# A change to a kernel

A Trainium2 kernel in Tile. Each change is traced through the code before it is run; then its result is given, and at the end why.

## The inputs

From the reference program:

~~~python
D_MODEL = 1024
BATCH = 1
SEQ = 512
DEPTH = 1
CHUNK = 128
RET_HEADS = 4
RET_DK = 128
RET_DV = 256
RET_QK_W = RET_HEADS * RET_DK
RET_V_W = RET_HEADS * RET_DV
SGU_GROUPS = 4
SGU_W = 1024
SGU_GW = SGU_W // SGU_GROUPS
D_FF = 2816
CONV_W = 3
ROPE_BASE = 10000.0
EPS = 1e-6
IN_SPLITS = (RET_QK_W, RET_QK_W, RET_V_W, RET_V_W, SGU_W, SGU_W, D_MODEL, D_MODEL)
IN_W = sum(IN_SPLITS)
HEAD_DIM = 64
A_HEADS = 8
A_KV_HEADS = 2
IDX_HEADS = 8
IDX_DIM = 64
TOPK_MAX = 256
B_HEADS = 8
B_KV_HEADS = 2
WINDOW = 128
Q_BLOCK = 128
D_FF_2 = 4 * D_MODEL
ROPE_THETA = 10000.0
RMS_EPS = 1e-6
LN_EPS = 1e-6
A_Q = A_HEADS * HEAD_DIM
A_KV = A_KV_HEADS * HEAD_DIM
IDX_Q = IDX_HEADS * IDX_DIM
B_Q = B_HEADS * HEAD_DIM
B_KV = B_KV_HEADS * HEAD_DIM
SPLIT_SIZES = (A_Q, A_KV, A_KV, IDX_Q, IDX_DIM, IDX_HEADS, B_Q, B_KV, B_KV, D_MODEL, D_MODEL)
D_IN = sum(SPLIT_SIZES)
_drawn_inputs = setup_inputs
def setup_inputs(seed=0):
    out = dict(first_inputs(seed))
    for name, value in second_inputs(seed + 1).items():
        if name != "x":
            out[name + "_2"] = value
    return out
def setup_inputs(seed=0):
    import zlib
    import numpy as np
    out = dict(_drawn_inputs(seed))
    spreads = {}
    factors = {'sgu_ln_b': 3.733,
     'b_spatial': 4.121,
     'conv_b': 3.042,
     'attn_norm_w_2': 8.0,
     'idx_k_norm_w_2': 8.0,
     'idx_k_norm_b_2': 8.0,
     'sinks_2': 41.012,
     'mlp_norm_w_2': 4.093,
     'final_norm_w_2': 8.05}
    for name, (base, spread) in spreads.items():
        noise = np.random.default_rng([zlib.crc32(name.encode()), seed]).standard_normal(out[name].shape)
        drawn = base * np.exp(spread * noise) if base else spread * noise
        out[name] = __import__('jax').numpy.asarray(drawn.astype(out[name].dtype))
    for name, factor in factors.items():
        out[name] = (out[name] * factor).astype(out[name].dtype)
    return out
~~~

## The kernel

This version passes the check below. Parts that the changes do not touch are left out, as marked.

~~~python
from contextlib import ExitStack
import concourse.bass as bass
import concourse.tile as tile
from concourse import mybir
from concourse._compat import with_exitstack
F32 = mybir.dt.float32
F32R = mybir.dt.float32r
AF = mybir.ActivationFunctionType
ALU = mybir.AluOpType
AX = mybir.AxisListType
PSUM = bass.MemoryType.PSUM
P = 128
T = 512
NT = 4
D = 1024
KD = 8
EPS = 1e-6
FF1 = 2816
NEG = -3.0e38
CUT = -3.2e38
GONE = -3.4e38
# ... lines 22 to 29 stand in the diff
]
COL_OFF = {}
_o = 0
for _n, _w in COLS:
    COL_OFF[_n] = _o
    _o += _w
NCOLS = _o
ROWS = [
    ("g_pre_mix", 1024), ("g_post_mix", 1024), ("g_pre_ffn", 1024), ("g_post_ffn", 1024),
    ("attn_norm_w_2", 1024), ("mlp_norm_w_2", 1024), ("final_norm_w_2", 1024), ("b_spatial", 512),
    ("idx_k_norm_w_2", 64), ("idx_k_norm_b_2", 64), ("sinks_2", 8), ("ret_decay_logit", 8),
]
ROW_OFF = {}
_o = 0
for _n, _w in ROWS:
    ROW_OFF[_n] = (_o, _w)
    _o += _w
NROWS = _o
# ... lines 48 to 76 stand in the diff
    tc: tile.TileContext,
    x_in, cols_in, rows_in, wsp_in, tabs1_in, tabs2_in,
    w_in, w_ret_o, w_sgu_o, w_out, w_up, w_down,
    w_in_2, w_branch_a_2, w_branch_b_2, w_out_2, w_up_2, w_down_2,
    out,
):
    nc = tc.nc
    ctx.enter_context(tc.manual_schedule())
# ... lines 85 to 87 left out
    big = ctx.enter_context(tc.tile_pool(name="big", bufs=13))
    wraw = ctx.enter_context(tc.tile_pool(name="wraw", bufs=NB_RAW))
    wsplit = ctx.enter_context(tc.tile_pool(name="wsplit", bufs=NB_SPLIT))
# ... lines 91 to 93 left out
    wv = Weave()
    def bigt(shape, name, dt=F32):
        return big.tile(shape, dt, tag="big", name=name)
    def tmp(shape, name, dt=F32):
        return tp.tile(shape, dt, tag="t4", name=name)
    def tmp2(shape, name, dt=F32):
        return tp2.tile(shape, dt, tag="t2", name=name)
    def ps(name="ps"):
        return pp.tile([P, 512], F32, tag="ps", name=name)
    def sm(w, name):
        return small.tile([P, 16], F32, tag="sm", name=name)[:, :w]
    def split(hi, lo, src, eng=None):
        nc.scalar.activation(hi, src, AF.Copy)
        (eng or nc.vector).tensor_tensor(lo, src, hi.bitcast(F32), ALU.subtract)
    plan = []
    def a_units(src, c0, nf):
        return [(src, 0, KD, c0 + f * P, P) for f in range(nf)]
    def b_units(src, c0, ncol=512, K=KD):
        nk = 1024 // ncol if ncol > 100 else KD
        return [(src, k0, nk, c0, ncol) for k0 in range(0, K, nk)]
    def down_units(src, K):
# ... lines 115 to 123 stand in the diff
    plan += a_units(w_in, 5120, 8)
    plan += a_units(w_ret_o, 0, 8)
    plan += down_units(w_out, KD)
    for f in range(22):
        plan += a_units(w_up, f * P, 1) + a_units(w_up, FF1 + f * P, 1)
    plan += down_units(w_down, 22)
    plan += b_units(w_in_2, 768) + b_units(w_in_2, 1280, 72)
    plan += b_units(w_in_2, 1352) + b_units(w_in_2, 1864, 256)
    plan += b_units(w_in_2, 0) + b_units(w_in_2, 512, 256)
    plan += a_units(w_in_2, 3144, 8)
    plan += [(w_branch_b_2, 0, 4, c * 256, 256) for c in range(4)]
    plan += a_units(w_in_2, 2120, 8)
    plan += [(w_branch_a_2, 0, 4, c * 256, 256) for c in range(4)]
    plan += down_units(w_out_2, KD)
    plan += a_units(w_up_2, 0, 32)
    plan += down_units(w_down_2, 32)
# ... lines 140 to 146 stand in the diff
                src, k0, nk, c0, ncol = plan[self.n_dma]
                t = wraw.tile([P, nk, ncol], F32, tag="wr", name="wr")
                nc.sync.dma_start(
                    out=t,
# ... lines 151 to 178 stand in the diff
        nc.tensor.matmul(q, lhs[1], rhs[0], start=False, stop=stop)
    class Act:
        def __init__(self, name, K):
            n = (K + 3) // 4
            self.hi = [bigt([P, 4, T], name + "h", F32R) for _ in range(n)]
            self.lo = [bigt([P, 4, T], name + "l", F32R) for _ in range(n)]
        def at(self, k, a, b):
# ... lines 186 to 207 stand in the diff
                            for k in range(K):
                                mm(q_[:, 256:], wslice(u_, k, 0, P), act.at(k, 256, T),
                                   k == 0, k == K - 1)
# ... lines 211 to 248 stand in the diff
                            wv.finish(pend[t])
                    for k in range(un[2]):
                        mm(qs[t][:, :ncol], act.at(un[1] + k, t * P, (t + 1) * P),
# ... lines 252 to 260 stand in the diff
        n = K // 2
        tail = []
        for kp in range(n):
            a = act_pair(kp)
            for c in range(2):
                u = W.take(units[2 * kp + c])
                if kp >= n - 2:
                    tail.append((kp, c, a, u))
                    continue
                for t in range(NT):
                    for k in range(2):
# ... lines 272 to 277 stand in the diff
                for kp, c_, a, u in tail:
                    if c_ != c:
                        continue
# ... lines 281 to 290 stand in the diff
    def gload(name, eng=None):
        t = gpool.tile([P, D], F32, tag="g", name="g")
        (eng or nc.gpsimd).dma_start(out=t, in_=rows(name))
        nc.vector.tensor_scalar(t, t, 32.0, None, op0=ALU.mult)
        return t
# ... lines 296 to 306 stand in the diff
    nc.scalar.activation(junk[:, 0:1], nhalf, AF.Gelu_apprx_tanh)
    x0 = [bigt([P, 2, D], "x0") for _ in range(2)]
    def load_x(t):
        nc.sync.dma_start(out=x0[t // 2][:, t % 2, :], in_=x_in[t * P:(t + 1) * P, :])
    load_x(0)
    g_pre = gload("g_pre_mix", nc.scalar)
    cols = const.tile([P, NCOLS], F32, name="cols")
    nc.scalar.dma_start(out=cols, in_=cols_in)
    load_x(1)
    W.pump(1)
    load_x(2)
    load_x(3)
    W.pump()
    wsp = const.tile([P, 512], F32, tag="wsp", name="wsp")
    nc.sync.dma_start(out=wsp, in_=wsp_in)
    tabs1 = const.tile([P, NT, 192], F32, tag="tabs", name="tabs1")
    nc.sync.dma_start(out=tabs1, in_=tabs1_in.rearrange("(t p) c -> p t c", p=P))
    dec = const.tile([P, 8], F32, name="dec")
    nc.sync.dma_start(out=dec, in_=rows("ret_decay_logit"))
    idxn = const.tile([P, 2, 64], F32, name="idxn")
    nc.sync.dma_start(out=idxn[:, 0, :], in_=rows("idx_k_norm_w_2"))
    nc.sync.dma_start(out=idxn[:, 1, :], in_=rows("idx_k_norm_b_2"))
    sinkb = const.tile([P, 8], F32, name="sinkb")
    nc.sync.dma_start(out=sinkb, in_=rows("sinks_2"))
# ... lines 331 to 336 stand in the diff
        nc.gpsimd.tensor_tensor(r, r, nhalf, ALU.pow)
        return r
    def rms(xt):
# ... lines 340 to 347 stand in the diff
        for half in range(2):
            q = ps()
            for i in range(4):
                k = half * 4 + i
                nc.tensor.transpose(q[:, i * P:(i + 1) * P], xn[:, k * P:(k + 1) * P], ident)
            sl = slice(t * P, (t + 1) * P)
            split(dst.hi[half][:, :, sl], dst.lo[half][:, :, sl], q.rearrange("p (a b) -> p a b", a=4))
    def transposes(q, src, n):
        for i in range(n):
            nc.tensor.transpose(q[:, i * P:(i + 1) * P], src[:, i * P:(i + 1) * P], ident)
    def rope(q, dst, H, hf, cos, sin, grouped=False):
        n = H * 2 * hf
        v = q[:, :n].rearrange("p (h s c) -> p h s c", h=H, s=2)
        ta, tb = tmp2([P, n], "rope"), tmp2([P, n], "rope")
        a, b = (i.rearrange("p (h s c) -> p h s c", h=H, s=2) for i in (ta, tb))
        nc.vector.tensor_tensor(a, v, cos[:, None, None, :].to_broadcast([P, H, 2, hf]), ALU.mult)
        for s in range(2):
            nc.vector.tensor_tensor(
                b[:, :, s, :], v[:, :, 1 - s, :],
                sin[:, s, :][:, None, :].to_broadcast([P, H, hf]), ALU.mult)
        if grouped:
# ... lines 369 to 382 stand in the diff
        y = tmp([P, D], "y")
        for c in range(2):
            sl = slice(c * 512, (c + 1) * 512)
# ... lines 386 to 399 stand in the diff
        st = sm(12, "bn")
        for i in range(2):
            nc.vector.bn_stats(st[:, i * 6:(i + 1) * 6], zrow(t)[:, i * 512:(i + 1) * 512])
# ... lines 403 to 413 stand in the diff
        nc.tensor.matmul(q, ones, wsp, start=True, stop=True)
        nc.scalar.activation(rb[:, 0, :], q, AF.Copy)
        sguT = Act("sgu", 8)
        state["sgu"] = sguT
        ad = tmp([P, 8, P], "ad")
        for ci in range(8):
            g = ci // 2
# ... lines 421 to 427 stand in the diff
            for n in range(NT):
                nc.tensor.matmul(
                    q[:, n * P:(n + 1) * P], zrow(n)[:, ci * P:(ci + 1) * P], wsp[:, g * P:(g + 1) * P],
                    start=True, stop=True)
            y = tmp2([P, T], "sg")
            nc.vector.scalar_tensor_tensor(
                y.rearrange("p (a b) -> p a b", a=4), q.rearrange("p (a b) -> p a b", a=4),
                col("sgu_ln_g", ci), ad[:, ci, :][:, None, :].to_broadcast([P, 4, P]),
# ... lines 436 to 449 stand in the diff
    def log_gamma():
        na = sm(8, "d1")
        nc.vector.tensor_scalar(na, dec, -1.0, None, op0=ALU.mult)
        nc.vector.tensor_tensor(na, na, dec, ALU.min)
        e = sm(8, "d2")
        nc.scalar.activation(e, na, AF.Exp)
        s = sm(8, "d3")
        nc.vector.tensor_scalar(s, e, 2.0, None, op0=ALU.add)
        nc.vector.reciprocal(s, s)
        nc.vector.tensor_tensor(s, s, e, ALU.mult)
        s2 = sm(8, "d4")
        nc.vector.tensor_tensor(s2, s, s, ALU.mult)
        p = sm(8, "d5")
# ... lines 463 to 468 left out
    def decay(hd):
        dd = tmp([P, 896], "dd")
        nc.gpsimd.iota(dd, [[1, 896]], base=-384, channel_multiplier=-1,
                       allow_small_or_imprecise_dtypes=True)
        a = tmp([P, 896], "arg")
        nc.vector.tensor_scalar(a, dd, 0.0, lg[:, 4 + hd:5 + hd], op0=ALU.min, op1=ALU.mult)
        nc.vector.tensor_scalar(dd, dd, 0.0, lg[:, hd:hd + 1], op0=ALU.max, op1=ALU.mult)
        nc.vector.tensor_tensor(a, dd, a, ALU.subtract)
        nc.scalar.activation(a, a, AF.Exp)
        return a
    qT = bigt([P, 4, T], "qT")
    def ret_rope(q, t, dst):
        tb = tmp2([P, 4, 2, 64], "rq")
        rope(q, tb, 4, 64, tabs1[:, t, 0:64], tabs1[:, t, 64:192].rearrange("p (s c) -> p s c", s=2))
        yield 1
        q2 = ps()
        transposes(q2, tb.rearrange("p h s c -> p (h s c)"), 4)
        nc.scalar.activation(
# ... lines 487 to 500 stand in the diff
                lambda t, q, c=c: nc.scalar.activation(
                    v[t // 2][:, t % 2, c * 512:(c + 1) * 512], q, AF.Copy))
    wv.finish(ropes)
    gT = [bigt([P, 4, T], "gT") for _ in range(2)]
    def gt(f):
        return gT[f // 4][:, f % 4, :]
    log_gamma()
    dense_a(a_units(w_in, 2048, 8), hT, lambda f, q: nc.scalar.activation(gt(f), q, AF.Silu))
    def retention(hd):
        U = decay(hd)
        yield 1
        sT = [tmp2([P, T], "sT") for _ in range(4)]
        for mc in range(4):
            q = ps()
            nc.tensor.matmul(q, kT[:, hd, mc * P:(mc + 1) * P], qT[:, hd, :], start=True, stop=True)
            o = 384 - 128 * mc
# ... lines 517 to 523 stand in the diff
                n = n2 * 2 + j
                for mc in range(4):
# ... lines 526 to 541 stand in the diff
                nc.tensor.transpose(q[:, n * P:(n + 1) * P], ob[n // 2][:, n % 2, c * P:(c + 1) * P], ident)
            f = hd * 2 + c
            nc.vector.tensor_tensor(gt(f), q, gt(f), ALU.mult)
    rets = [wv.spawn(retention(hd), lag=1 + 3 * hd) for hd in range(4)]
    def ev(f, q):
        s = tmp2([P, T], "sig")
        nc.scalar.activation(s, q, AF.Sigmoid)
        nc.gpsimd.tensor_tensor(m(f), m(f), s, ALU.mult)
    dense_a(a_units(w_in, 6144, 8), hT, ev)
    aT = [bigt([P, 4, T], "aT")]
    dense_a(a_units(w_in, 5120, 4), hT,
            lambda f, q: nc.scalar.activation(aT[0][:, f, :], q, AF.Sigmoid))
    wv.finish(rets)
    aT.append(bigt([P, 4, T], "aT"))
    oT_ = Act("osT", 8)
    def os_split(f):
        split(oT_.hi[f // 4][:, f % 4, :], oT_.lo[f // 4][:, f % 4, :], gt(f))
# ... lines 559 to 562 left out
    dense_a(a_units(w_in, 5120 + 512, 4), hT, ev)
    mT = Act("mT", 8)
    def ev(f, q):
# ... lines 566 to 568 left out
        split(mT.hi[f // 4][:, f % 4, :], mT.lo[f // 4][:, f % 4, :], a)
    g_post = gload("g_post_mix")
    g_ffn = gload("g_pre_ffn")
    dense_a(a_units(w_ret_o, 0, 8), oT_, ev)
    xs = [bigt([P, 2, D], "xs") for _ in range(2)]
    def xrow(t):
        return xs[t // 2][:, t % 2, :]
    for t in range(NT):
        nc.gpsimd.dma_start(out=xrow(t), in_=x_in[t * P:(t + 1) * P, :])
# ... lines 578 to 589 stand in the diff
            hid[fa] = [tmp2([P, T], "hid") for _ in range(2)]
        o = hid[fa][side]
        f = fa + 22 * side
        nc.scalar.activation(o, q, AF.Identity, bias=col("conv_b", f), scale=col("conv_w1", f))
        nc.vector.scalar_tensor_tensor(
            o[:, 1:], q[:, :T - 1], col("conv_w0", f), o[:, 1:], ALU.mult, ALU.add)
        nc.vector.scalar_tensor_tensor(
            o[:, :T - 1], q[:, 1:], col("conv_w2", f), o[:, :T - 1], ALU.mult, ALU.add)
        if side == 1:
# ... lines 599 to 621 stand in the diff
    norms = []
# ... lines 623 to 632 stand in the diff
    causal = const.tile([P, P], F32, name="causal")
    nc.gpsimd.memset(causal, 0.0)
    nc.gpsimd.affine_select(causal, causal, [[-1, P]], ALU.is_ge, NEG, 0, 1)
    band = const.tile([P, 256], F32, name="band")
    nc.gpsimd.memset(band, 0.0)
    nc.gpsimd.affine_select(band, band, [[-1, 256]], ALU.is_ge, MASKED, 128, 1)
    nc.gpsimd.affine_select(band, band, [[1, 256]], ALU.is_gt, MASKED, 0, -1)
    iqT, bqT, aqT = None, None, None
    keys = bigt([P, 4, T], "keys")
    ikT, bkT = keys[:, 0, :], keys[:, 1, :]
    vb = keys[:, 2, :].rearrange("p (t c) -> p t c", t=NT)
    wk_t = bigt([P, 2048], "work")
    work = wk_t[:, 0:1152]
    akT = wk_t[:, 1152:1664]
    iw = wk_t[:, 1664:1696].rearrange("p (t c) -> p t c", t=NT)
    va = const.tile([P, NT, P], F32, tag="wsp", name="va")
    vab = [va, vb]
    woff = [None, 0, 256, 640]
    def cs(t):
        return tabs2[:, t, 0:32], tabs2[:, t, 32:96].rearrange("p (s c) -> p s c", s=2)
    def q_rope(q, t, dst, scale, grouped):
        tb = tmp2([P, 8, 2, 32], "rq2")
        cos, sin = cs(t)
        rope(q, tb, 8, 32, cos, sin, grouped)
        yield 1
        q2 = ps()
        transposes(q2, tb.rearrange("p h s c -> p (h s c)"), 4)
        nc.scalar.activation(
            dst[:, :, t * P:(t + 1) * P], q2.rearrange("p (a b) -> p a b", a=4), AF.Copy, scale=scale)
    def kv(q, t, dst, vdst):
        nc.scalar.activation(vdst[:, t, :], q[:, P:2 * P], AF.Copy)
        tb = tmp2([P, 2, 2, 32], "rk2")
        cos, sin = cs(t)
        rope(q, tb, 2, 32, cos, sin)
        yield 1
        q2 = ps()
        transposes(q2, tb.rearrange("p h s c -> p (h s c)"), 1)
        nc.vector.tensor_copy(dst[:, t * P:(t + 1) * P], q2[:, :P])
    def ikw(q, t):
        nc.vector.tensor_scalar(iw[:, t, :], q[:, 64:72], (8.0 ** -0.5) * (64.0 ** -0.5), None, op0=ALU.mult)
        st = sm(6, "bnr")
        nc.vector.bn_stats(st, q[:, :64])
        mv = sm(2, "mvr")
        nc.vector.bn_aggr(mv, st[:, None, :])
        r = rpow(mv[:, 1:2], EPS, "rr")
        kk = tmp2([P, 5, 64], "ik")
        nc.vector.tensor_scalar(kk[:, 0, :], q[:, :64], mv[:, 0:1], r, op0=ALU.subtract, op1=ALU.mult)
# ... lines 680 to 691 left out
        yield 1
        q2 = ps()
        transposes(q2, kk[:, 3:5, :].rearrange("p a b -> p (a b)"), 1)
        nc.vector.tensor_copy(ikT[:, t * P:(t + 1) * P], q2[:, :P])
    def indexer(t):
        n = (t + 1) * P
        d = t * P
        wk = work[:, woff[t]:woff[t] + n]
        for hd in range(8):
            q = ps()
            lo = (hd % 2) * 64
            nc.tensor.matmul(q[:, :n], iqT[lo:lo + 64, hd // 2, t * P:(t + 1) * P], ikT[lo:lo + 64, :n],
                             start=True, stop=True)
            s = tmp2([P, T], "relu")
            nc.scalar.activation(s[:, :n], q[:, :n], AF.Relu)
            wt = iw[:, t, hd:hd + 1]
            if hd == 0:
                nc.vector.tensor_scalar(wk[:, :d], s[:, :d], wt, None, op0=ALU.mult)
# ... lines 710 to 723 stand in the diff
        qT, kT = ((aqT, akT), (bqT, bkT))[br]
        k0 = 0 if br == 0 else max(0, t - 1)
        nk = t + 1 - k0
        n = nk * P
        if br == 0:
            mask = band[:, P:] if t == 0 else work[:, woff[t]:woff[t] + n]
        else:
            mask = band[:, 256 - n:]
        if n > 256:
            pr = [tmp2([P, T], "pr") for _ in range(2)]
        else:
            pp_ = tmp2([P, 2, 256], "pr")
            pr = [pp_[:, i, :] for i in range(2)]
        mx = sm(2, "mx")
        for i in range(2):
            hd = 2 * j + i
            q = ps()
            lo = (hd // 4) * 64
            nc.tensor.matmul(q[:, :n], qT[lo:lo + 64, hd % 4, t * P:(t + 1) * P],
                             kT[lo:lo + 64, k0 * P:k0 * P + n], start=True, stop=True)
# ... lines 744 to 747 left out
        nm = sm(2, "nm")
        nc.vector.tensor_scalar(nm, mx, -1.0, None, op0=ALU.mult)
        sums = sm(2, "sums")
        for i in range(2):
            nc.scalar.activation(pr[i][:, :n], pr[i][:, :n], AF.Exp, bias=nm[:, i:i + 1],
                                 accum_out=sums[:, i:i + 1])
        if br == 1:
            es = sm(2, "es")
# ... lines 756 to 766 stand in the diff
            q = ps()
            for b in range(nb):
                for i in range(2):
                    s = (b * 2 + i) * P
                    nc.tensor.transpose(q[:, s:s + P], pr[i][:, (b0 + b) * P:(b0 + b + 1) * P], ident)
            o = tmp2([P, 2, 2, P], "pT")
# ... lines 773 to 793 stand in the diff
            lambda t, q: done["iq"].append(run(q_rope(q, t, iqT, 1.0, False))), halves=True, pend=norms)
    dense_b(b_units(w_in_2, 1280, 72), hT2, lambda t, q: done["ik"].append(run(ikw(q, t))))
    bqT = bigt([P, 4, T], "bqT")
    wv.finish(done["iq"])
    def index_all():
# ... lines 799 to 804 stand in the diff
            lambda t, q: done["bq"].append(run(q_rope(q, t, bqT, 0.125, True))))
    dense_b(b_units(w_in_2, 1864, 256), hT2,
            lambda t, q: done["bk"].append(run(kv(q, t, bkT, vab[1]))))
# ... lines 808 to 814 stand in the diff
            lambda t, q: done["ak"].append(run(kv(q, t, akT, vab[0]))))
    class Branch:
        def __init__(self, src):
            self.hi, self.lo = bigt([P, 4, T], "obh", F32R), bigt([P, 4, T], "obl", F32R)
            for j in range(4):
                split(self.hi[:, j, :], self.lo[:, j, :], src[:, j, :])
        def at(self, k, a, b):
            return self.hi[:, k, a:b], self.lo[:, k, a:b]
    def br_units(src):
        return [(src, 0, 4, c * 256, 256) for c in range(4)]
# ... lines 825 to 836 stand in the diff
    Ya = [bigt([P, 4, T], "Ya") for _ in range(2)]
    def ya(f):
        return Ya[f // 4][:, f % 4, :]
    dense_a(a_units(w_in_2, 2120, 8), hT2, lambda f, q: nc.scalar.activation(ya(f), q, AF.Copy))
    W.eng = nc.vector
    wv.finish([att, idx_task])
    for i in range(2):
        nc.scalar.activation(Ya[i], Ya[i], AF.Sigmoid)
    oa = Branch(oaT)
    state = {}
    def ev(f, q):
        if f % 4 == 0:
            state[f // 4] = bigt([P, 4, T], "mh", F32R), bigt([P, 4, T], "ml", F32R)
        nc.vector.tensor_tensor(ya(f), ya(f), q, ALU.mult)
        nc.gpsimd.tensor_tensor(ya(f), ya(f), y(f), ALU.add)
        h_, l_ = state[f // 4]
        split(h_[:, f % 4, :], l_[:, f % 4, :], ya(f))
    g_mlp = gload("mlp_norm_w_2")
    g_fin = gload("final_norm_w_2")
    dense_a(br_units(w_branch_a_2), oa, ev, K=4)
    def mix_pair(kp):
        h_, l_ = state[kp // 2]
        o = 2 * (kp % 2)
        return lambda k, a, b: (h_[:, o + k, a:b], l_[:, o + k, a:b])
    h3T = Act("h3T", KD)
    norms = []
    def fin(t, c, q2):
# ... lines 864 to 870 stand in the diff
        return u2[k // 4][:, k % 4, :] if k < 28 else u2[7 + k - 28]
    def relu2(f, q):
        if f < 28 and f % 4 == 0:
            u2.append(bigt([P, 4, T], "u2"))
        elif f >= 28:
            u2.append(tmp2([P, T], "u2"))
# ... lines 877 to 883 stand in the diff
        if c == 0:
            return
        r = rms(xrow(t))
        o = tmp([P, D], "o")
        nc.vector.scalar_tensor_tensor(o, xrow(t), r, g_fin, ALU.mult, ALU.mult)
        nc.sync.dma_start(out=out[t * P:(t + 1) * P, :], in_=o)
    down(w_down_2, 32, lazy(u2at, 16), fin)
_WEIGHTS = ["w_in", "w_ret_o", "w_sgu_o", "w_out", "w_up", "w_down",
            "w_in_2", "w_branch_a_2", "w_branch_b_2", "w_out_2", "w_up_2", "w_down_2"]
# ... lines 893 to 899 left out
def kernel(**inputs):
# ... lines 901 to 903 left out
    from concourse.bass_utils import run_bass_kernel_spmd as _run
# ... lines 905 to 907 left out
    rows = np.concatenate([a[n].reshape(1, -1) for n, w in ROWS], axis=1)
    wsp = a["w_spatial"].transpose(2, 0, 1).reshape(P, 512)
    feed = [("x", a["x"].reshape(T, D)), ("cols", cols), ("rows", rows), ("wsp", wsp),
            ("tabs1", _tables(128)), ("tabs2", _tables(64))]
    for n in _WEIGHTS:
        w = a[n]
        feed.append((n, w.reshape(w.shape[-2:])))
    nc = _bacc.Bacc("TRN2", target_bir_lowering=False, num_devices=1)
    arrays, args = {}, []
    for name, v in feed:
        v = np.ascontiguousarray(v)
        arrays[f"in_{name}_dram"] = v
        args.append(nc.dram_tensor(f"in_{name}_dram", v.shape, mybir.dt.from_np(v.dtype),
                                   kind="ExternalInput").ap())
    args.append(nc.dram_tensor("out_0_dram", (T, D), mybir.dt.float32, kind="ExternalOutput").ap())
# ... lines 923 to 926 left out
~~~

## The check

Each version is built for the chip and then run in the instruction-level simulator with its race detector on. The run must end, and the outputs must be finite and agree with the reference within bounds. A version can fail by a data race, a semaphore race, a deadlock, NaN or inf, wrong values, a read of memory that it has not written, or a refusal by the build. The simulator fills memory that was never written with NaN and refuses most reads of bytes that still belong to an earlier tile. Tile gives a tile its slot at its first write; tiles of one tag take their slots in the order in which the code first writes them, while other ready work may be reordered; a deadlock over slots is found when the kernel is built.

## Change 1, to the kernel above

~~~diff
--- before.py
+++ after.py
@@ -22,8 +22,9 @@
 MASKED = -1.0e30
 NB_RAW = 3
 NB_SPLIT = 5
-LEAD = 2
-SWA_PER = 2
+LEAD = 3
+SWA_EVERY = 0.8
+ATT_EVERY = 0.7
 COLS = [
     ("sgu_ln_g", 8), ("sgu_ln_b", 8),
     ("conv_w0", 44), ("conv_w1", 44), ("conv_w2", 44), ("conv_b", 44),
@@ -48,29 +49,39 @@
 class Weave:
     def __init__(self):
         self.tasks = []
+        self.cur = 1.0
+        self.inside = False
     def spawn(self, gen, lag=0):
         t = {"gen": gen, "cd": lag, "done": False}
         self.tasks.append(t)
         return t
+    def run(self, gen):
+        t = self.spawn(gen)
+        self._step(t)
+        if not self.inside:
+            t["cd"] += self.cur
+        return t
     def _step(self, t):
         try:
-            n = next(t["gen"])
-            t["cd"] = 1 if n is None else n
+            t["cd"] += next(t["gen"])
         except StopIteration:
             t["done"] = True
             self.tasks.remove(t)
-    def tick(self):
+    def tick(self, w=1.0):
+        self.inside = True
         for t in list(self.tasks):
             if t["done"]:
                 continue
-            t["cd"] -= 1
-            if t["cd"] <= 0:
+            t["cd"] -= w
+            if t["cd"] <= 1e-6:
+                t["cd"] = 0
                 self._step(t)
+        self.inside = False
     def finish(self, ts):
         if isinstance(ts, dict):
             ts = [ts]
         while any(not t["done"] for t in ts):
-            self.tick()
+            self.tick(0.5)
 @with_exitstack
 def tile_kernel(
     ctx: ExitStack,
@@ -115,9 +126,8 @@
         return [(src, k0, 2, c * 512, 512) for k0 in range(0, K, 2) for c in range(2)]
     plan += a_units(w_in, 3072, 8)
     plan += b_units(w_in, 4096) + b_units(w_in, 4608)
-    plan += b_units(w_in, 0)
+    plan += b_units(w_in, 0) + b_units(w_in, 512)
     plan += a_units(w_sgu_o, 0, 8)
-    plan += b_units(w_in, 512)
     plan += b_units(w_in, 1024) + b_units(w_in, 1536)
     plan += a_units(w_in, 2048, 8)
     plan += a_units(w_in, 6144, 8)
@@ -140,7 +150,7 @@
     class Stream:
         def __init__(self):
             self.raw, self.ready = {}, {}
-            self.n_dma = self.n_split = self.n_taken = self.n_done = 0
+            self.n_dma = self.n_hi = self.n_split = self.n_taken = self.n_done = 0
             self.eng = nc.vector
         def pump(self, limit=NB_RAW):
             while self.n_dma < len(plan) and self.n_dma - self.n_split < limit:
@@ -151,28 +161,38 @@
                     in_=src[k0 * P:(k0 + nk) * P, c0:c0 + ncol].rearrange("(k p) n -> p k n", p=P))
                 self.raw[self.n_dma] = t
                 self.n_dma += 1
-        def split_next(self, lead):
-            while (self.n_split < self.n_dma and self.n_split - self.n_done < NB_SPLIT
-                   and self.n_split < self.n_taken + lead):
-                _, _, nk, _, ncol = plan[self.n_split]
+        def flush(self):
+            while self.n_split < self.n_hi:
+                i = self.n_split
+                hi, lo = self.ready[i]
+                self.eng.tensor_tensor(lo, self.raw.pop(i), hi.bitcast(F32), ALU.subtract)
+                self.n_split += 1
+                self.pump()
+        def advance(self, lead):
+            self.flush()
+            while (self.n_hi < self.n_dma and self.n_hi - self.n_done < NB_SPLIT
+                   and self.n_hi < self.n_taken + lead):
+                _, _, nk, _, ncol = plan[self.n_hi]
                 hi = wsplit.tile([P, nk, ncol], F32R, tag="wh", name="wh")
                 lo = wsplit.tile([P, nk, ncol], F32R, tag="wl", name="wl")
-                split(hi, lo, self.raw.pop(self.n_split), self.eng)
-                self.ready[self.n_split] = (hi, lo)
-                self.n_split += 1
-                self.pump()
+                nc.scalar.activation(hi, self.raw[self.n_hi], AF.Copy)
+                self.ready[self.n_hi] = (hi, lo)
+                self.n_hi += 1
         def take(self, unit):
             assert plan[self.n_taken] == unit, (self.n_taken, plan[self.n_taken][1:], unit[1:])
             i = self.n_taken
             self.n_taken += 1
-            self.split_next(0)
+            if i >= self.n_hi:
+                self.advance(0)
+            if i >= self.n_split:
+                self.flush()
             return self.ready.pop(i)
         def done(self, n=1):
             self.n_done += n
     W = Stream()
-    def tick():
-        W.split_next(LEAD)
-        wv.tick()
+    def tick(w=1.0):
+        W.advance(LEAD)
+        wv.tick(w)
     def mm(q, lhs, rhs, start, stop):
         nc.tensor.matmul(q, lhs[0], rhs[0], start=start, stop=False)
         nc.tensor.matmul(q, lhs[0], rhs[1], start=False, stop=False)
@@ -186,22 +206,23 @@
             return self.hi[k // 4][:, k % 4, a:b], self.lo[k // 4][:, k % 4, a:b]
     def wslice(u, k, a, b):
         return u[0][:, k, a:b], u[1][:, k, a:b]
-    def dense_a(units, act, evac, cuts=(0,), K=KD, pend=None):
+    def dense_a(units, act, evac, first=0, K=KD, pend=None):
         fi = 0
-        first = cuts[0]
+        held = []
+        w = K / KD
         if pend:
             wv.finish(pend[:2])
-        held = []
         for un in units:
             u = W.take(un)
             for f in range(un[4] // P):
                 q = ps()
                 if len(held) < first:
+                    wv.cur = w / 2
                     for k in range(K):
                         mm(q[:, :256], wslice(u, k, f * P, (f + 1) * P), act.at(k, 0, 256),
                            k == 0, k == K - 1)
                     held.append((u, q))
-                    tick()
+                    tick(w / 2)
                     if len(held) == first:
                         wv.finish(pend)
                         for u_, q_ in held:
@@ -211,38 +232,27 @@
                             W.done()
                             evac(fi, q_)
                             fi += 1
-                            tick()
+                            tick(w / 2)
                     continue
+                wv.cur = w
                 for k in range(K):
                     mm(q, wslice(u, k, f * P, (f + 1) * P), act.at(k, 0, T), k == 0, k == K - 1)
                 if f == un[4] // P - 1:
                     W.done()
                 evac(fi, q)
                 fi += 1
-                tick()
+                tick(w)
     def dense_b(units, act, evac, halves=False, pend=None):
         ncol = units[0][4]
         qs = [None] * NT
-        if not halves:
+        us = []
+        groups = [(0, 1), (2, 3)] if halves else [(0, 1, 2, 3)]
+        for gi, g in enumerate(groups):
             for i, un in enumerate(units):
-                u = W.take(un)
-                for t in range(NT):
-                    if i == 0:
-                        qs[t] = ps()
-                    for k in range(un[2]):
-                        mm(qs[t][:, :ncol], act.at(un[1] + k, t * P, (t + 1) * P),
-                           wslice(u, k, 0, ncol), un[1] + k == 0, un[1] + k == KD - 1)
-                    if i == len(units) - 1:
-                        evac(t, qs[t])
-                W.done()
-                tick()
-            return
-        us = []
-        for h2 in range(2):
-            for i, un in enumerate(units):
-                if h2 == 0:
+                if gi == 0:
                     us.append(W.take(un))
-                for t in (2 * h2, 2 * h2 + 1):
+                wv.cur = len(g) * un[2] * max(ncol, 256) / 4096
+                for t in g:
                     if i == 0:
                         qs[t] = ps()
                         if pend:
@@ -252,9 +262,9 @@
                            wslice(us[i], k, 0, ncol), un[1] + k == 0, un[1] + k == KD - 1)
                     if i == len(units) - 1:
                         evac(t, qs[t])
-                if h2:
+                if gi == len(groups) - 1:
                     W.done()
-                tick()
+                tick(wv.cur)
     def down(src, K, act_pair, finish):
         units = down_units(src, K)
         q2 = [[ps(), ps()] for _ in range(NT)]
@@ -272,6 +282,7 @@
                         mm(q2[t][c], a(k, t * P, (t + 1) * P), wslice(u, k, 0, 512),
                            kp == 0 and k == 0, False)
                 W.done()
+                wv.cur = 1.0
                 tick()
         for t in range(NT):
             for c in range(2):
@@ -281,10 +292,11 @@
                     for k in range(2):
                         mm(q2[t][c], a(k, t * P, (t + 1) * P), wslice(u, k, 0, 512),
                            False, kp == n - 1 and k == 1)
+                wv.cur = 0.5
                 if t == NT - 1:
                     W.done(2)
                 finish(t, c, q2[t])
-                tick()
+                tick(0.5)
     def rows(name):
         o, w = ROW_OFF[name]
         return bass.AP(tensor=rows_in.tensor, offset=rows_in.offset + o, ap=[[0, P], [1, w]])
@@ -296,11 +308,7 @@
     def col(name, i, n=1):
         o = COL_OFF[name] + i
         return cols[:, o:o + n]
-    def run(gen, extra=1):
-        t = wv.spawn(gen)
-        wv._step(t)
-        t["cd"] += extra
-        return t
+    run = wv.run
     nhalf = const.tile([P, 1], F32, name="nhalf")
     nc.vector.memset(nhalf, -0.5)
     junk = const.tile([P, D], mybir.dt.bfloat16, name="junk")
@@ -331,6 +339,10 @@
     ident = const.tile([P, P], F32, name="ident")
     nc.gpsimd.memset(ident, 0.0)
     nc.gpsimd.affine_select(ident, ident, [[-1, P]], ALU.not_equal, 1.0, 0, 1)
+    ones = tmp2([P, P], "ones")
+    nc.vector.memset(ones, 1.0)
+    rb = tmp([P, 2, 512], "rb")
+    nc.gpsimd.dma_start(out=rb[:, 1, :], in_=rows("b_spatial"))
     def rpow(src, eps, name):
         r = sm(1, name)
         nc.gpsimd.tensor_scalar(r, src, eps, None, op0=ALU.add)
@@ -340,8 +352,9 @@
         ss = sm(1, "ss")
         nc.scalar.activation(junk, xt, AF.Square, accum_out=ss)
         return rpow(ss, D * EPS, "rstd")
-    def norm_T(t, xt, g, dst, lag=1):
+    def norm_T(t, xt, g, dst, lag=0.5):
         r = rms(xt)
+        yield lag
         xn = tmp([P, D], "xn")
         nc.vector.scalar_tensor_tensor(xn, xt, r, g, ALU.mult, ALU.mult)
         yield lag
@@ -369,14 +382,11 @@
             a, b = (i.rearrange("p (g j c) -> p g j c", g=2, j=4) for i in (ta, tb))
             dst = dst.rearrange("p (j g) s c -> p g j (s c)", g=2)
         nc.gpsimd.tensor_tensor(dst, a, b, ALU.add)
-    sums = {}
-    def post_norm(t, c, q, g):
-        if c == 0:
-            sums[t] = sm(2, "ss2")
-        ss = sums[t]
-        nc.scalar.activation(junk[:, :512], q[c], AF.Square, accum_out=ss[:, c:c + 1])
-        if c == 0:
-            return
+    def post_norm(t, q, g):
+        ss = sm(2, "ss2")
+        nc.scalar.activation(junk[:, :512], q[0], AF.Square, accum_out=ss[:, 0:1])
+        yield 99
+        nc.scalar.activation(junk[:, :512], q[1], AF.Square, accum_out=ss[:, 1:2])
         s1 = sm(1, "ss1")
         nc.gpsimd.tensor_tensor(s1, ss[:, 0:1], ss[:, 1:2], ALU.add)
         r = rpow(s1, D * EPS, "rstd2")
@@ -386,14 +396,26 @@
             nc.vector.scalar_tensor_tensor(y[:, sl], q[c], r, g[:, sl], ALU.mult, ALU.mult)
             eng = (nc.gpsimd, nc.vector)[c]
             eng.tensor_tensor(xrow(t)[:, sl], xrow(t)[:, sl], y[:, sl], ALU.add)
+        yield 0.5
+    def post_chain(norms, t, c, q, g, g_next, dst):
+        if c == 0:
+            def chain():
+                yield from post_norm(t, q, g)
+                yield from norm_T(t, xrow(t), g_next, dst)
+            norms.append(run(chain()))
+        else:
+            norms[t]["cd"] = 0
+            wv._step(norms[t])
+            norms[t]["cd"] += wv.cur
     hT = Act("hT", KD)
     norms = [run(norm_T(t, x0[t // 2][:, t % 2, :], g_pre, hT)) for t in range(NT)]
     wv.finish(norms[:2])
     uT = [bigt([P, 4, T], "uT") for _ in range(2)]
     dense_a(a_units(w_in, 3072, 8), hT,
             lambda f, q: nc.scalar.activation(uT[f // 4][:, f % 4, :], q, AF.Gelu_apprx_tanh),
-            cuts=(4,), pend=norms)
+            first=4, pend=norms)
     z = [bigt([P, 2, D], "z") for _ in range(2)]
+    znorms = []
     def zrow(t):
         return z[t // 2][:, t % 2, :]
     def z_norm(t):
@@ -403,11 +425,8 @@
         mv = sm(2, "mv")
         nc.vector.bn_aggr(mv, st.rearrange("p (a b) -> p a b", a=2))
         r = rpow(mv[:, 1:2], EPS, "rz")
+        yield 0.5
         nc.vector.tensor_scalar(zrow(t), zrow(t), mv[:, 0:1], r, op0=ALU.subtract, op1=ALU.mult)
-    ones = tmp2([P, P], "ones")
-    nc.vector.memset(ones, 1.0)
-    rb = tmp([P, 2, 512], "rb")
-    nc.gpsimd.dma_start(out=rb[:, 1, :], in_=rows("b_spatial"))
     state = {}
     def sgu():
         q = ps()
@@ -421,7 +440,8 @@
             nc.vector.scalar_tensor_tensor(
                 ad[:, ci, :], rb[:, 0, g * P:(g + 1) * P], col("sgu_ln_b", ci),
                 rb[:, 1, g * P:(g + 1) * P], ALU.mult, ALU.add)
-        yield 8
+        yield 10
+        wv.finish(znorms)
         for ci in range(8):
             g = ci // 2
             q = ps()
@@ -436,14 +456,14 @@
                 ALU.mult, ALU.add)
             nc.gpsimd.tensor_tensor(y, uT[ci // 4][:, ci % 4, :], y, ALU.mult)
             split(sguT.hi[ci // 4][:, ci % 4, :], sguT.lo[ci // 4][:, ci % 4, :], y)
-            if ci % 3 == 2:
+            if ci % 2 == 1:
                 yield 1
     sgu_task = run(sgu())
     for c in range(2):
         def ev(t, q, c=c):
             nc.scalar.activation(zrow(t)[:, c * 512:(c + 1) * 512], q, AF.Gelu_apprx_tanh)
             if c == 1:
-                z_norm(t)
+                znorms.append(run(z_norm(t)))
         dense_b(b_units(w_in, 4096 + c * 512), hT, ev)
     lg = const.tile([P, 8], F32, name="lg")
     dd = None
@@ -487,14 +507,14 @@
             dst[:, :, t * P:(t + 1) * P], q2.rearrange("p (a b) -> p a b", a=4), AF.Copy)
     ropes = []
     dense_b(b_units(w_in, 0), hT, lambda t, q: ropes.append(run(ret_rope(q, t, qT))))
+    kT = bigt([P, 4, T], "kT")
+    dense_b(b_units(w_in, 512), hT, lambda t, q: ropes.append(run(ret_rope(q, t, kT))))
     wv.finish(sgu_task)
     sguT = state["sgu"]
     M = [bigt([P, 4, T], "M") for _ in range(2)]
     def m(f):
         return M[f // 4][:, f % 4, :]
     dense_a(a_units(w_sgu_o, 0, 8), sguT, lambda f, q: nc.vector.tensor_copy(m(f), q))
-    kT = bigt([P, 4, T], "kT")
-    dense_b(b_units(w_in, 512), hT, lambda t, q: ropes.append(run(ret_rope(q, t, kT))))
     v = [bigt([P, 2, D], "v") for _ in range(2)]
     for c in range(2):
         dense_b(b_units(w_in, 1024 + c * 512), hT,
@@ -517,7 +537,7 @@
             nc.vector.scalar_tensor_tensor(
                 sT[mc], q, float(P) ** -0.5, U[:, o:o + T], ALU.mult, ALU.mult)
         yield 1
-        ob = [tmp2([P, 2, 256], "ob") for _ in range(2)]
+        qs, rs, mvs = [], [], []
         for n2 in range(2):
             q = ps()
             for j in range(2):
@@ -526,16 +546,20 @@
                     nc.tensor.matmul(
                         q[:, j * 256:(j + 1) * 256], sT[mc][:, n * P:(n + 1) * P],
                         v[mc // 2][:, mc % 2, hd * 256:(hd + 1) * 256], start=(mc == 0), stop=(mc == 3))
-            for j in range(2):
-                n = n2 * 2 + j
                 qq = q[:, j * 256:(j + 1) * 256]
                 st = sm(6, "bnr")
                 nc.vector.bn_stats(st, qq)
                 mv = sm(2, "mvr")
                 nc.vector.bn_aggr(mv, st[:, None, :])
-                r = rpow(mv[:, 1:2], EPS, "rr")
-                nc.vector.tensor_scalar(ob[n2][:, j, :], qq, mv[:, 0:1], r, op0=ALU.subtract, op1=ALU.mult)
-        yield 2
+                qs.append(qq)
+                mvs.append(mv)
+                rs.append(rpow(mv[:, 1:2], EPS, "rr"))
+        yield 1
+        ob = [tmp2([P, 2, 256], "ob") for _ in range(2)]
+        for n in range(4):
+            nc.vector.tensor_scalar(ob[n // 2][:, n % 2, :], qs[n], mvs[n][:, 0:1], rs[n],
+                                    op0=ALU.subtract, op1=ALU.mult)
+        yield 1
         for c in range(2):
             q = ps()
             for n in range(NT):
@@ -578,12 +602,25 @@
     h2T = Act("h2T", KD)
     norms = []
     def fin(t, c, q2):
-        post_norm(t, c, q2, g_post)
-        if c:
-            norms.append(run(norm_T(t, xrow(t), g_ffn, h2T, 3)))
+        post_chain(norms, t, c, q2, g_post, g_ffn, h2T)
     down(w_out, KD, lambda kp: lambda k, a, b: mT.at(2 * kp + k, a, b), fin)
+    def lazy(get, n):
+        made = {}
+        def make(kp):
+            if kp < n and kp not in made:
+                s = bigt([P, 2, 2, T], "ls", F32R)
+                for k in range(2):
+                    split(s[:, 0, k, :], s[:, 1, k, :], get(2 * kp + k))
+                made[kp] = lambda k, a, b: (s[:, 0, k, a:b], s[:, 1, k, a:b])
+        def pair(kp):
+            make(kp)
+            make(kp + 1)
+            return made[kp]
+        pair.make = make
+        return pair
     act = [bigt([P, 4, T], "act") for _ in range(6)]
     hid = {}
+    lz = lazy(lambda k: act[k // 4][:, k % 4, :], 11)
     def conv(f, q):
         fa, side = f // 2, f % 2
         if side == 0:
@@ -599,23 +636,12 @@
             a, b = hid.pop(fa)
             nc.scalar.activation(a, a, AF.Gelu_apprx_tanh)
             nc.gpsimd.tensor_tensor(act[fa // 4][:, fa % 4, :], a, b, ALU.mult)
+            if fa == 18:
+                lz.make(0)
     units = []
     for f in range(22):
         units += a_units(w_up, f * P, 1) + a_units(w_up, FF1 + f * P, 1)
-    dense_a(units, h2T, conv, cuts=(4,), pend=norms)
-    def lazy(get, n):
-        made = {}
-        def make(kp):
-            if kp < n and kp not in made:
-                s = bigt([P, 2, 2, T], "ls", F32R)
-                for k in range(2):
-                    split(s[:, 0, k, :], s[:, 1, k, :], get(2 * kp + k))
-                made[kp] = lambda k, a, b: (s[:, 0, k, a:b], s[:, 1, k, a:b])
-        def pair(kp):
-            make(kp)
-            make(kp + 1)
-            return made[kp]
-        return pair
+    dense_a(units, h2T, conv, first=4, pend=norms)
     g_post1 = gload("g_post_ffn")
     g_att = gload("attn_norm_w_2")
     state = {}
@@ -623,10 +649,8 @@
     def fin(t, c, q2):
         if t == 0 and c == 0:
             state["hT2"] = Act("hT2", KD)
-        post_norm(t, c, q2, g_post1)
-        if c:
-            norms.append(run(norm_T(t, xrow(t), g_att, state["hT2"], 3)))
-    down(w_down, 22, lazy(lambda k: act[k // 4][:, k % 4, :], 11), fin)
+        post_chain(norms, t, c, q2, g_post1, g_att, state["hT2"])
+    down(w_down, 22, lz, fin)
     hT2 = state["hT2"]
     tabs2 = const.tile([P, NT, 96], F32, tag="tabs", name="tabs2")
     nc.gpsimd.dma_start(out=tabs2, in_=tabs2_in.rearrange("(t p) c -> p t c", p=P))
@@ -710,14 +734,16 @@
                 nc.vector.scalar_tensor_tensor(wk[:, d:], s[:, d:n], wt, causal, ALU.mult, ALU.add)
             else:
                 nc.vector.scalar_tensor_tensor(wk, s[:, :n], wt, wk, ALU.mult, ALU.add)
-            if hd % 4 == 3:
-                yield 1
+            if hd % 2 == 1:
+                yield 0.5
+    def top_keys(t):
+        wk = work[:, woff[t]:woff[t] + (t + 1) * P]
         for rnd in range(16):
             m8 = sm(8, "m8")
             nc.vector.max(m8, wk)
             nc.vector.match_replace(wk, m8, wk, GONE)
-            if rnd % 4 == 3:
-                yield 1
+            if rnd % 2 == 1:
+                yield 0.5
         nc.vector.tensor_scalar(wk, wk, CUT, MASKED, op0=ALU.is_gt, op1=ALU.mult)
     def attend(br, t, j, oT):
         g = j // 2
@@ -756,11 +782,12 @@
             nc.vector.tensor_tensor(es, sinkb[:, 2 * j:2 * j + 2], nm, ALU.add)
             nc.scalar.activation(es, es, AF.Exp)
             nc.vector.tensor_tensor(sums, sums, es, ALU.add)
+        yield 0.5
         rs = sm(2, "rs")
         nc.vector.reciprocal(rs, sums)
         for i in range(2):
             nc.vector.tensor_scalar(pr[i][:, :n], pr[i][:, :n], rs[:, i:i + 1], None, op0=ALU.mult)
-        yield 1
+        yield 0.5
         pT = {}
         for b0 in range(0, nk, 2):
             nb = min(2, nk - b0)
@@ -773,21 +800,20 @@
             nc.scalar.activation(o[:, :nb].rearrange("p b i t -> p (b i t)"), q[:, :nb * 2 * P], AF.Copy)
             for b in range(nb):
                 pT[b0 + b] = o[:, b]
-        yield 1
+        yield 0.5
         q = ps()
         for i in range(2):
             for b in range(nk):
                 nc.tensor.matmul(q[i * 64:(i + 1) * 64, :P], vab[br][:, k0 + b, g * 64:(g + 1) * 64],
                                  pT[b][:, i, :], start=(b == 0), stop=(b == nk - 1))
         nc.vector.tensor_copy(oT[:, j, t * P:(t + 1) * P], q[:, :P])
-    def stagger(gens, per=1):
+    def stagger(gens, every):
         live = []
-        for i, g_ in enumerate(gens):
-            live.append(run(g_, 0))
-            if i % per == per - 1:
-                yield 1
+        for g_ in gens:
+            live.append(run(g_))
+            yield every
         while any(not t["done"] for t in live):
-            yield 1
+            yield 0.5
     done = {"iq": [], "ik": [], "bq": [], "bk": [], "aq": [], "ak": []}
     iqT = bigt([P, 4, T], "iqT")
     dense_b(b_units(w_in_2, 768), hT2,
@@ -799,6 +825,8 @@
         yield 1
         for t in range(1, NT):
             yield from indexer(t)
+        for t in range(1, NT):
+            yield from top_keys(t)
     idx_task = wv.spawn(index_all())
     W.eng = nc.gpsimd
     dense_b(b_units(w_in_2, 1352), hT2,
@@ -808,7 +836,7 @@
     obT = bigt([P, 4, T], "obT")
     aqT = bigt([P, 4, T], "aqT")
     wv.finish(done["bk"])
-    swa = wv.spawn(stagger([attend(1, t, j, obT) for t in range(NT) for j in range(4)], SWA_PER))
+    swa = wv.spawn(stagger([attend(1, t, j, obT) for t in range(NT) for j in range(4)], SWA_EVERY))
     dense_b(b_units(w_in_2, 0), hT2,
             lambda t, q: done["aq"].append(run(q_rope(q, t, aqT, 0.125, True))))
     dense_b(b_units(w_in_2, 512, 256), hT2,
@@ -825,12 +853,11 @@
     Y = [bigt([P, 4, T], "Y") for _ in range(2)]
     def y(f):
         return Y[f // 4][:, f % 4, :]
-    dense_a(a_units(w_in_2, 3144, 4), hT2, lambda f, q: nc.scalar.activation(y(f), q, AF.Copy))
+    dense_a(a_units(w_in_2, 3144, 8), hT2, lambda f, q: nc.scalar.activation(y(f), q, AF.Copy))
     wv.finish([swa] + done["aq"] + done["ak"])
     ob = Branch(obT)
     oaT = bigt([P, 4, T], "oaT")
-    att = wv.spawn(stagger([attend(0, t, j, oaT) for t in range(NT) for j in range(4)], 1))
-    dense_a(a_units(w_in_2, 3144 + 512, 4), hT2, lambda f, q: nc.scalar.activation(y(f + 4), q, AF.Copy))
+    att = wv.spawn(stagger([attend(0, t, j, oaT) for t in range(NT) for j in range(4)], ATT_EVERY))
     for i in range(2):
         nc.scalar.activation(Y[i], Y[i], AF.Sigmoid)
     dense_a(br_units(w_branch_b_2), ob, lambda f, q: nc.vector.tensor_tensor(y(f), y(f), q, ALU.mult), K=4)
@@ -864,7 +891,7 @@
         sl = slice(c * 512, (c + 1) * 512)
         nc.vector.tensor_tensor(xrow(t)[:, sl], xrow(t)[:, sl], q2[c], ALU.add)
         if c:
-            norms.append(run(norm_T(t, xrow(t), g_mlp, h3T, 2)))
+            norms.append(run(norm_T(t, xrow(t), g_mlp, h3T)))
     down(w_out_2, KD, mix_pair, fin)
     u2 = []
     def u2at(k):
@@ -877,7 +904,7 @@
         s = tmp2([P, T], "r2")
         nc.scalar.activation(s, q, AF.Relu)
         (nc.vector if f % 2 else nc.gpsimd).tensor_tensor(u2at(f), s, s, ALU.mult)
-    dense_a(a_units(w_up_2, 0, 32), h3T, relu2, cuts=(4,), pend=norms)
+    dense_a(a_units(w_up_2, 0, 32), h3T, relu2, first=4, pend=norms)
     def fin(t, c, q2):
         sl = slice(c * 512, (c + 1) * 512)
         nc.vector.tensor_tensor(xrow(t)[:, sl], xrow(t)[:, sl], q2[c], ALU.add)
~~~

### Trace

1. Hunks in order.
   - Constants: `LEAD = 3`, `SWA_EVERY`, `ATT_EVERY`.
   - `Weave`: fractional countdowns, a `run` method, an `inside` flag.
   - Plan: `b_units(w_in, 512)` moves before `w_sgu_o`.
   - `Stream`: splits into a `hi` phase and a later `flush` (tags wr, wh, wl).
   - `dense_a`, `dense_b`, `down`: weighted ticks.
   - `ones` (t2) and `rb` (t4) are made earlier.
   - `norm_T`, `post_norm`, `z_norm`: new yields, with values held in `sm`.
   - `sgu`: calls `wv.finish(znorms)` from inside a task.
   - `kT` (big) is written earlier.
   - `retention` holds two PSUM banks over a yield.
   - `lz.make(0)` runs inside `conv` (big).
   - `top_keys` runs after all indexers; `attend` gains a stage.
   - All of `Y` is written before `Branch(obT)`.

2. Stream. Can `take` miss its unit? For a new unit i, `advance(0)` flushes, which makes `n_split = n_hi = i`. `pump` keeps `n_dma` up to i+3, so the `hi` loop reaches i, and `flush` writes `lo` before `ready.pop(i)`. `flush` never looks up a popped entry, because `take` flushes first whenever `i >= self.n_split`. Raw tiles: `n_dma - n_split < 3`, and `pump` follows the subtract that is the last reader. Split tiles: `n_hi - n_done < NB_SPLIT` gives at most five live per tag. The four held units of `first=4`, of halves and of the `down` tail all fit. `lo` reads `hi.bitcast(F32)`, as `split` did. Sound.

3. Plan order. The new plan is 3072, 4096, 4608, 0, 512, sgu_o, 1024. The code calls `dense_b(b_units(w_in, 512)...)` before `w_sgu_o`. 3144 with 8 units precedes branch b in both. The assert in `take` holds.

4. `wv.finish(znorms)` inside `sgu`: could it tick and re-enter its own running generator, which Python refuses? `sgu` is run with `wv.cur = 1`, so `yield 10` gives a countdown of 11. Each z `dense_b` has four units of 4·2·512/4096 = 1, so eight ticks leave 3. Each `z_norm` starts in the eighth unit with 0.5 + 1 = 1.5; tick 8 leaves 0.5 and tick 9 ends it. `sgu` resumes at tick 11, when all four are done, so `finish` never ticks. `znorms` is filled by then. This closes by count only, with two ticks of margin.

5. Big slots (13) around `sgu`. At ci=0..3: hT 4, uT 2, z 2, sguT 2, qT 1 = 11. `uT[0]` is last read at ci=3, so from ci=4 the sum is 4+1+2+4+1 = 12, and 13 even with kT. `sgu` ends by tick 15, before kT's ropes start writing after unit 16. M then makes 4+4+1+1+2 = 12.

6. Big slots in the FFN: `lz.make(0)` at `fa == 18` has xs 2, h2T 4, act 5 and ls 1 = 12. `act[5]` at fa=20 makes 13. The second ls tile comes in `down`, after h2T's last read. It reads act rows 2 and 3, finished long before.

7. Order of the mask. Does any branch-0 `attend` read `work` before `top_keys` ends? Ticks are counted from `idx_task`. Tick 1 takes `yield 1`, and the ik tasks (countdown 3, minus the tick of 2, minus 1) end in that same tick. Indexer steps run on ticks 2 to 13, since every tick is at least 0.5 and advances one step. Eight yields per `top_keys` put the final mask operations on ticks 22, 30 and 38. The code gives 4 + 2 ticks, about 2 for `finish(done["bk"])`, 4 + 2 for aq and ak, and 8 for 3144: 22. `finish` of `swa` spawns its last two attends on half ticks and runs to about 30. `att` then spawns its four t=0 calls about every second half tick, 31 to 37, so t=1 comes near 39, and t=3 eight attends later. Every mask is written first, and `idx_task` also precedes `att` in the task list. No early read.

8. Big slots in the second layer.
   - Before Y: hT2 4, xs 2, keys, work, iqT, bqT, obT, aqT = 12.
   - iqT is last read on tick 13. Y[0] is first written after about tick 14, and Y[1] four units later: 4+2+1+1+1+1+1+2 = 13.
   - `Branch(obT)`: does it reach 14? hT2 4, xs 2, work, aqT, obT, Y 2, obh, obl = 13, because bqT and keys (ikT, bkT, vb) have no reader left once `swa` and the indexers are through.
   - oaT replaces obT: 13. Ya replaces ob: 4+2+1+1+1+2+2 = 13.
   
   All are full yet none goes over.

9. PSUM. `retention` keeps two banks between steps, and retentions start three ticks apart, so only one pair is held beside `dense_a`'s bank. The j=1 group's `start=True` in the same bank clears bits, not data: the Trainium skill's PSUM page says `first_mm` clears bits only, and the j=0 group has already stopped. `bn_stats` reading that bank before the j=1 matmuls is a same-bank pair that Tile orders. In `down` all eight banks are live. `post_chain` reads `q[1]` in its c=1 step before its `norm_T` asks for a bank, so two are free. `norms[t]` exists, because c=0 appended it.

10. t2, t4 and sm counts; the pool sizes are in left-out lines.
    - t2 in branch 0 at t=2 with unit ticks: new pr 2, two older pr pairs 4, pT 2 = 8. The earlier version's windowed attends beside four ropes already called for about ten in code order (two pr, two pT, four rope outputs, two rope temporaries).
    - t4: `rb` adds one beside four `xn`. A waiting `xn` needs only PE transposes of an earlier one, which do not wait on that vector write.
    - sm: `z_norm` and `retention` peak near nine. This is undecided from print, but the tiles are 64 bytes per partition.

11. Remaining operands. GpSimd gets no PSUM operand: the `lo` subtract in `flush`, `rpow` and the `ss` add, among others, read and write SBUF. `ones` and `rb` are written before `sgu` reads them. `stagger` inside a tick leaves `inside` true, so children get no extra countdown. Both `lazy` and `lz` are defined before `conv` runs.

12. Weighing. The riskiest accesses are `wv.finish(znorms)` within a tick, closed by `yield 10` against the 1.5 countdown, and the big pool at exactly 13, closed by the last reads of uT, iqT and keys. No printed line leads to a failure. What remains is a slot deadlock from an unseen pool size. The forecast is a pass.

Verdict before the run: it passes the check (chance of passing: 82 in 100).

### Result

The version passed the check.

## Why change 1 passed

A near version deadlocked:

~~~text
DeadlockException: Deadlock detected!
Tile wr_7970 (needed by I-7971, InstDMACopy from kernel.py::159) is waiting for a slot of tag 'wr' (without tag= or offset=, a tile's tag is its name) of pool 'wraw' (bufs=3); all of that tag's slots are held by wr_7747, wr_7824, wr_7897.
Tile Y_7555 (needed by I-7895, InstActivation from kernel.py::852) is waiting for a slot of tag 'big' of pool 'big' (bufs=13); all of that tag's slots are held by Y_7554, aqT_7007, bqT_6626, hT2h_6022, hT2h_6023, hT2l_6024, hT2l_6025, iqT_6247, keys_6244, obT_7006, work_6245, xs_3312, xs_3313.
If the tiles on a line above must be live at the same time, raise bufs= for their tag or give some of them another tag.
[cut]
~~~

From that version to this one:

~~~diff
--- before.py
+++ after.py
@@ -737,4 +737,6 @@
             if hd % 2 == 1:
                 yield 0.5
+    def top_keys(t):
+        wk = work[:, woff[t]:woff[t] + (t + 1) * P]
         for rnd in range(16):
             m8 = sm(8, "m8")
@@ -824,4 +826,6 @@
         for t in range(1, NT):
             yield from indexer(t)
+        for t in range(1, NT):
+            yield from top_keys(t)
     idx_task = wv.spawn(index_all())
     W.eng = nc.gpsimd
~~~

The easiest place to break was the `big` pool (`bufs=13`) when the second `Y` tile is first written. Before `Y`, twelve slots are live: hT2 4, xs 2, keys, work, iqT, bqT, obT, aqT. `Y[0]` makes thirteen, so `Y[1]` needs iqT released.

Code rule: `idx_task` advances one step per tick. With `top_keys` run after all indexers, the twelve matmul steps fall on ticks 2 to 13, while `Y[1]` is first written after tick 18 (4+2+2+4+2, then four units). iqT has no reader left by then.

In the near version the sixteen rounds stand inside `indexer(t)`, so each t takes 4+8 steps. The matmuls of t=3 that read iqT then fall on ticks 26 to 29, behind the write of `Y[1]`. The message agrees: Y_7555, wanted by the InstActivation I-7895, waits while iqT_6247 is among the thirteen holders. The later indexer work likely stands behind that blocked activation; the full cycle is cut from the message. The wait for wr_7970 is likely a consequence, the weight stream having stopped. The lines `for t in range(1, NT):` / `yield from top_keys(t)` keep it right.

On a chip. No chip run of this version is shown, and a pass in the simulator leaves that open.

The trace in hindsight. The forecast was right. Step 8 decided it, with the last iqT read on tick 13 that follows from step 7; its twelve tiles before `Y`, with `Y[0]`, are the thirteen holders in the message. Step 5 counts one slot too many at ci=0..3: qT is first written on tick 13, after ci=4 and 5, so that sum is 10, not 11, which errs on the safe side. Step 10 rested on pool sizes in left-out lines and stayed undecided; the pass settles that the t2, t4 and sm slots suffice, and also that `wv.finish(znorms)` inside a task does not re-enter its own generator. Step 8 did not work out that keeping the top-k rounds inside `indexer` would move the last iqT read to tick 29; it did name iqT's last read as what closes the full pool.

To carry over. When a change moves steps of an interleaved task, recount on which tick the last reader of each tile in a full pool is traced, and compare it with the tick at which the next tile of that tag is first written.
